# A change to a kernel

A Trainium2 kernel in raw Bass. Each change is traced through the code before it is run; then its result is given, and at the end why.

## The inputs

From the reference program:

~~~python
D_MODEL = 1024
BATCH = 1
SEQ = 128
DEPTH = 2
DEC_BATCH = 1
DEC_SEQ = 512
PAST_LEN = 128
GRID_W = 64
ROPE_THETA = 10000.0
EPS = 1e-6
Q_BLOCK = 128
N_BRANCH = 4
BRANCH_W = D_MODEL // 4
GDN_HEADS = 4
GDN_DK = BRANCH_W // GDN_HEADS
GDN_DV = BRANCH_W // GDN_HEADS
GDN_CHUNK = 64
CONV_K = 5
DIFF_HEADS = 4
DIFF_DV = BRANCH_W // DIFF_HEADS
DIFF_DQK = DIFF_DV // 2
SGU_GROUPS = 4
SGU_DIM = BRANCH_W // SGU_GROUPS
SPATIAL_CHUNK = 128
GQA_HEADS = 4
GQA_KV_HEADS = 2
GQA_DH = BRANCH_W // GQA_HEADS
N_GROUPS = 4
EXPERTS_PER_GROUP = 4
N_EXPERTS = N_GROUPS * EXPERTS_PER_GROUP
TOP_K_INNER = 2
D_EXPERT = D_MODEL // 4
IN_COLS = sum(IN_WIDTHS)
kernel_name = 'hybrid_diffusion_prefix_trunk'
~~~

The reference program's inputs, by name, type and shape:

~~~text
x_prompt: float32 [1, 128, 1024]
x_sample: float32 [1, 512, 1024]
state_gdn: float32 [1, 2, 2, 4, 64, 64]
cache_diff_k: float32 [1, 2, 128, 4, 64]
cache_diff_v: float32 [1, 2, 128, 4, 64]
cache_gqa_k: float32 [1, 2, 128, 2, 64]
cache_gqa_v: float32 [1, 2, 128, 2, 64]
c: float32 [1, 1024]
c_ctx: float32 [1024]
ada_w: float32 [2, 1024, 6144]
ada_b: float32 [2, 6144]
norm1: float32 [2, 1024]
norm2: float32 [2, 1024]
w_in: float32 [2, 1024, 6928]
gdn_conv: float32 [2, 5, 768]
gdn_a_log: float32 [2, 2, 4]
gdn_dt_bias: float32 [2, 2, 4]
gdn_norm: float32 [2, 64]
diff_lambda: float32 [2, 4, 32]
diff_norm: float32 [2, 64]
sgu_norm: float32 [2, 256]
sgu_ws: float32 [2, 4, 128, 128]
sgu_b: float32 [2, 4, 128]
gqa_qnorm: float32 [2, 64]
gqa_knorm: float32 [2, 64]
w_branch: float32 [2, 4, 256, 1024]
w_out: float32 [2, 1024, 1024]
moe_wg: float32 [2, 1024, 4]
moe_bg: float32 [2, 4]
moe_we: float32 [2, 1024, 16]
moe_be: float32 [2, 16]
moe_w1: float32 [2, 16, 1024, 256]
moe_w3: float32 [2, 16, 1024, 256]
moe_w2: float32 [2, 16, 256, 1024]
final_norm: float32 [1024]
~~~

## The kernel

This version passes the check below. Parts that the changes do not touch are left out, as marked.

~~~python
import math
from contextlib import ExitStack
import numpy as np
import concourse.bass as bass
from concourse import mybir
F32 = mybir.dt.float32
I32 = mybir.dt.int32
ALU = mybir.AluOpType
ACT = mybir.ActivationFunctionType
AX = mybir.AxisListType
P = 128
D = 1024
KD = D // P
DEPTH = 2
CTX, LAT = 128, 512
T = CTX + LAT
NT = T // P
EPS = 1e-6
GRID_W = 64
# ... lines 20 to 24 left out
CONV_OUT = CONV_IN - 2 * (CONV // 2)
QKV_COLS = NQKV * P
TOK_COLS = 2064
# ... lines 28 to 30 left out
HS = 64
HU = 36
MT = HU // 2
NS = 6
VISITS = HU // NS
PASSES = NS // 2
# ... lines 37 to 43 left out
def constants():
# ... lines 45 to 47 left out
    parts, at, where = [], 0, {}
# ... lines 49 to 51 left out
        where[name] = (at, a.shape[1])
# ... lines 53 to 70 left out
    row, col = (tok // GRID_W).astype(np.float32), (tok % GRID_W).astype(np.float32)
# ... lines 72 to 74 left out
        ar, ac = row[:, None] * inv[None, :], col[:, None] * inv[None, :]
# ... lines 76 to 82 left out
    put("row", np.tile(np.arange(HS), (P, 1)))
# ... lines 84 to 91 left out
    return np.ascontiguousarray(np.concatenate(parts, 1)), where, layer, ids
XT = 0
MODB = XT + KD * T
PTOK = MODB + 4 * D
MERGED = PTOK
OT = PTOK + NT * D
QPRE = PTOK + NT * TOK_COLS
OALL = QPRE + NQKV * CONV_IN
RING = OALL + NT * D
RING_WORDS = 12288
TMP = RING + RING_WORDS
ARENA = max(TMP + 2048, NS * 6144 + 6400)
class Own:
    def __init__(self, eng, sem):
        self.eng, self.sem, self.n = eng, sem, {}
    def tell(self, ins, sem):
        self.n[sem.name] = self.n.get(sem.name, 0) + 1
        ins.then_inc(sem, 1)
        self.eng.wait_ge(sem, self.n[sem.name])
    def link(self, ins):
        self.tell(ins, self.sem)
    def send(self, ins, sem):
        self.n[sem.name] = self.n.get(sem.name, 0) + 1
        ins.then_inc(sem, 1)
    def settle(self, sem):
        self.eng.wait_ge(sem, self.n[sem.name])
def build(nc, a, outs, where):
    ctx = ExitStack()
    ds = bass.ds
    with ctx:
# ... lines 122 to 128 stand in the diff
        slots = sb("slots", [P, NT * 2], I32)
        slot_cols = sb("slot_cols", [P, MT, 1], I32)
        slot_ids = slot_cols[:, :, :].rearrange("p j o -> p (j o)")
        wrow = sb("wrow", [P, HU + 1, 1], I32)
        slot_col = sb("slot_col", [P, NT * 2, 1], I32)
        psum = ctx.enter_context(nc.psum_tensor("psum", [P, 8, 512], F32))
        mod_rows = nc.dram_tensor("mod_rows", [DEPTH, 2, 6 * D], F32).ap()
        tok_rows = nc.dram_tensor("tok_rows", [T, D], F32).ap()
        y_rows = nc.dram_tensor("y_rows", [MT * P, D], F32).ap()
# ... lines 138 to 140 left out
        def c_(name):
            at, w = where[name]
            return consts[:, at:at + w]
        def ar(at, *shape):
            n = int(np.prod(shape))
            v = arena[:, at:at + n]
            if len(shape) == 2:
                v = v.rearrange("p (a b) -> p a b", b=shape[1])
            elif len(shape) == 3:
                v = v.rearrange("p (a b c) -> p a b c", b=shape[1], c=shape[2])
            return v
        def sm(at, *shape):
            n = int(np.prod(shape))
            v = small[:, at:at + n]
            if len(shape) == 2:
                v = v.rearrange("p (a b) -> p a b", b=shape[1])
            elif len(shape) == 3:
                v = v.rearrange("p (a b c) -> p a b c", b=shape[1], c=shape[2])
            return v
        def bank(i, n=1):
            return psum[:, i:i + n, :].rearrange("p a b -> p (a b)")
# ... lines 162 to 171 left out
        Q = {n: ctx.enter_context(nc.semaphore(n)) for n in "g0 g1 f0 f1 f2 f3 wa0 wa1 wa2 wa3 wa4 wa5 wb0 wb1 wb2 wb3 wb4 wb5".split()}
        q_sems = list(Q.values())
        assert [s.num for s in q_sems] == list(range(Q["g0"].num, Q["g0"].num + len(q_sems)))
# ... lines 175 to 181 left out
        def bc(v, shape, axis):
            return v.unsqueeze(axis).broadcast_to([P, *shape])
# ... lines 184 to 209 left out
        def ada_row(own, done, row, b, bias, gain):
            add = nc.vector.tensor_tensor(row, psum[:, b, 0:256], bias, ALU.add)
            if gain is None:
                own.tell(add, done)
            else:
                own.link(add)
                own.tell(nc.vector.scalar_tensor_tensor(row, row, 1.0, gain, ALU.add, ALU.mult), done)
        def store_ada(sp, layer, i0, n, src, sem):
            dst = mod_rows[ds(layer, 1), :, i0 * D:(i0 + n) * D].rearrange("a s (i c j) -> s c (a i) j", i=n, c=4)
            for st in range(2):
                sp.dma_start(dst[st], src[st:P:CT, :, :]).then_inc(sem, 16)
# ... lines 221 to 228 left out
                src = psum[:, b, 2 * i * P:2 * (i + 1) * P].rearrange("p (w c s) -> p s c w", w=2, c=4)[:, 0:2]
                own.send(nc.vector.tensor_copy(mcol[:, 2 * i:2 * i + 2, :].rearrange("p s (c w) -> p s c w", c=4), src), done)
        def row_of(layer, st, at):
# ... lines 232 to 238 stand in the diff
        W = {n: ctx.enter_context(nc.semaphore(n)) for n in "gl_ps gl_done gw0 gw1 gs0 gs1 gs2".split()}
        XF = sems("last", X_NAMES + "gain own_a own_v std done out")
        G = sems("gdn", "conv_in tiny_in own_a own_v own_p conv sig silu sq ssq sqrt qkn tr_ps tr_done ab_abs "
                        "ab_exp la gcol_ps gcols gexps g_ps kk_ps kq_ps gsub dt bt mm bs t_ps t_done u_ps x_new xt_half xt_new "
                        "xt0 x0_ps x0 g16_ps kk16_ps kk16 e16_in e16_out d16 lb_ps x16 picks ksqs_ps r_new y_ps y_done my_ps o_done kd st_ps s_new s_in s_out zero osig gt_ps gt_done grow_out dec_in")
        B = sems("att", "in_b in_ws osq oreduced ostd own_a own_v own_p sq rstd_in rstd qd_ready roped tr_ps tr_done ctx_out sc_ps "
                        "qstd mx e comb rl pt_ps pt_done o_ps o_done wt_ps wt_done vn z_ps z_done lam_e lam ssd sstd "
# ... lines 246 to 252 stand in the diff
        ptok = ar(PTOK, NT, TOK_COLS)
        qpre = ar(QPRE, NQKV, CONV_IN)
        slotN = ada_slot(OALL)
        rowsN, biasN, gainN = ar(OALL + 4096, 3, 256), ar(MODB, 3, 256), ar(TMP + 2048, 256)
        TW = -(-TOK_COLS // 5)
        tok_chunks = [(QKV_COLS + at, min(TW, TOK_COLS - at)) for at in range(0, TOK_COLS, TW)]
        chunks = tok_chunks[:1] + [(0, 512), (512, 256)] + tok_chunks[1:]
        items = []
        for n, (at, w) in enumerate(chunks):
# ... lines 262 to 284 left out
        def load_later_chunks(sp, S, layer):
# ... lines 286 to 296 left out
            sp.wait_ge(S["xm"], NT)
# ... lines 298 to 312 left out
        def turn_tile(pe, S, t):
            pe.wait_ge(S["xm"], t + 1)
# ... lines 315 to 355 left out
        def copy_turned(act, own, S, t):
            st = 0 if t == 0 else 1
# ... lines 358 to 371 left out
            own.tell(nc.vector.tensor_scalar(xm2[:, t % 2, :], h[:, t, :], rstd[:, t:t + 1], None, ALU.mult), S["xm"])
# ... lines 373 to 388 left out
        with nc.Block() as block:
            @block.sync
            def _(sp):
# ... lines 392 to 407 left out
                sp.wait_ge(PN["consts_in"], 16)
            @block.tensor
            def _(pe):
# ... lines 411 to 421 left out
            def _(act):
                own = Own(act, PN["own_a"])
                act.dma_start(consts[:, 0:P], a["consts"][:, 0:P]).then_inc(PN["ident_in"], 16)
                act.wait_ge(PN["cond_loaded"], 32)
                own.tell(nc.scalar.activation(ar(2 * KD, 2 * KD), ar(0, 2 * KD), ACT.Sigmoid), PN["sig"])
                act.wait_ge(PN["cond_ready"], 1)
# ... lines 428 to 434 stand in the diff
                for t in range(1, NT):
                    tile_std(own, PN, t, junkP)
                    if t >= 2:
# ... lines 438 to 441 left out
            def _(v):
                own = Own(v, PN["own_v"])
# ... lines 444 to 447 left out
                v.wait_ge(PN["sig"], 1)
# ... lines 449 to 494 left out
        def gate_evacuator(act, own, l, first):
            copied = [first]
            def evac(n):
                n = min(n, GITEMS)
                for i in range(copied[0], n):
# ... lines 500 to 503 left out
                    nc.scalar.activation(gout[:, i % 3, :], psum[:, gate_bank(i), 0:HT], ACT.Copy).then_inc(W["gl_done"], 1)
                copied[0] = max(copied[0], n)
            return evac
        for l in range(DEPTH):
            qkv = ar(MODB, NQKV, CONV_OUT)
            o_all = ar(OALL, NT, D)
            g0 = RING
# ... lines 511 to 531 left out
            sig = ar(TMP, 2, CONV_OUT)
# ... lines 533 to 581 left out
            with nc.Block() as block:
                @block.sync
                def _(sp):
# ... lines 585 to 608 left out
                def _(pe):
# ... lines 610 to 654 left out
                    for t in range(NT):
# ... lines 656 to 662 left out
                        for hh in range(H):
                            base, c = (hh % 2) * DK, hh // 2
                            kt = qkv[base:base + DK, 2 + c, pos(t):pos(t) + P]
                            ins = nc.tensor.matmul(psum[:, half_ + hh % 2, c * P:(c + 1) * P],
                                                   kt, kt, start=True, stop=True)
# ... lines 668 to 686 left out
                    for step in range(NT):
                        tiles = tiles_of(step)
                        Xt = Xts[step % 2]
                        for S_free, first, col in (("s_new", 0, 2), ("o_done", 2, 0)):
# ... lines 691 to 693 left out
                            for d, t in enumerate(tiles):
                                for hh in range(H):
                                    base, c = (hh % 2) * DK, hh // 2
                                    kt = qkv[base:base + DK, 2 + c, pos(t):pos(t) + P]
                                    other = qkv[base:base + DK, col + c, pos(t):pos(t) + P]
                                    ins = nc.tensor.matmul(psum[:, first + hh % 2, (2 * d + c) * P:(2 * d + c + 1) * P],
                                                           kt, other, start=True, stop=True)
# ... lines 701 to 771 left out
                        for d, t in enumerate(tiles):
# ... lines 773 to 776 left out
                            ins.then_inc(G["y_ps"], 1)
# ... lines 778 to 791 left out
                def _(act):
# ... lines 793 to 803 left out
                    for c in range(4):
# ... lines 805 to 809 left out
                        own.tell(nc.scalar.activation(sig[:, c % 2, :], bank(2 * (c % 2), 2)[:, 0:CONV_OUT], ACT.Sqrt,
                                                      bias=eps64_col if c < 2 else eps_col,
                                                      scale=float(DK) if c < 2 else 1.0), G["sqrt"])
# ... lines 813 to 844 left out
                    for step in range(NT):
# ... lines 846 to 870 left out
                        for d in range(2):
                            act.wait_ge(G["y_ps"], 2 * step + d + 1)
# ... lines 873 to 875 left out
                def _(v):
# ... lines 877 to 1013 left out
                def _(g):
# ... lines 1015 to 1018 left out
                    for c in range(NQKV):
                        g.wait_ge(G["sig"], c + 1)
# ... lines 1021 to 1036 left out
                    for step in range(NT):
# ... lines 1038 to 1053 left out
                        if step < NT - 1:
                            if step >= 1:
                                g.wait_ge(G["y_ps"], 2 * step)
# ... lines 1057 to 1112 left out
            with nc.Block() as block:
                @block.sync
                def _(sp):
# ... lines 1116 to 1140 left out
                def _(pe):
# ... lines 1142 to 1208 left out
                    def values(i):
                        t, j = att_items[i]
                        nkt = 1 if t == 0 else 5
                        pe.wait_ge(B["pt_done"], i + 1)
                        if i:
                            pe.wait_ge(B["o_done"], outs_of(i))
                        for k in range(nkt):
                            start, stop = k == 0, k == nkt - 1
                            if j < H:
                                val = (vcb if t and k == 0 else ptok[:, k, C_VB:C_VB + 256])[:, j * DK:(j + 1) * DK]
                                ins = nc.tensor.matmul(o_ps, PT[i % 2][:, k, :], val, start=start, stop=stop)
                            else:
                                val = vcd if t and k == 0 else ptok[:, k, C_VD:C_VD + 128]
                                for kv in range(2):
                                    rows = slice(kv * DK, (kv + 1) * DK)
                                    ins = nc.tensor.matmul(o2_ps[rows, :], val[:, rows], PT[(i - 1 + kv) % 2][:, k, :],
                                                           start=start, stop=stop)
                        ins.then_inc(B["o_ps"], 1)
# ... lines 1227 to 1240 left out
                def _(act):
# ... lines 1242 to 1300 left out
                def _(v):
# ... lines 1302 to 1416 left out
                def _(g):
# ... lines 1418 to 1463 left out
            biasM, gainM, rowsM = (ar(RING + 10368, 3, 256), ar(RING + 10368 + 768, 256), ar(RING + 10368 + 1024, 3, 256))
# ... lines 1465 to 1470 left out
            wtop = sm(266, NT, 2)
            e16 = sm(280, NT, 16)
            sel1, sel2, assign = sm(360, NT, 16), sm(440, NT, 16), sm(520, NT + 1, 16)
# ... lines 1474 to 1478 left out
            cmp_ = ar(TMP + D, HU, 16)
            over = ar(TMP + D, 16, MAXT)
            sums = ar(TMP + D, 16, 16)
            sel_slot = ar(TMP + D, 2, NT * 16)
            texp = ar(TMP + D + HU * 16, HU)
            beyond = ar(TMP + D + HU * 17, HU)
            same = ar(TMP + D + HU * 18, NS, VISITS - 1)
            by_stream = texp.rearrange("p (s v) -> p s v", s=NS)
            wge = ar(TMP + D + HU * 19, KD, 20)
            wges = [ar(TMP + D + HU * 19 + (st + 1) * 160, KD, 20) for st in range(2)]
            scale_f, shift_f = (ar(RING + 12160 + i * 16, 2, KD) for i in range(2))
            bias2 = ar(RING + 12192, 2, 20)
            shifted = ar(TMP + D + HU * 19 + 480, KD, 20)
            shift_sum = ar(TMP + D + HU * 19 + 640, 2, 20)
            ge = ar(RING, NT * 2, HU + 1)
# ... lines 1494 to 1499 stand in the diff
            waX = [Q[f"wa{i}"] for i in range(NS)]
            gX = [Q["g0"], Q["g1"]]
            unit_of = lambda u: (u % NS) * VISITS + u // NS
            column_of = lambda j: (j % PASSES) * VISITS + j // PASSES
            rows_of = lambda name: a[name].rearrange("l e (p k) n -> (l e p) (k n)", p=P)
            w1r, w3r, w2r = rows_of("moe_w1"), rows_of("moe_w3"), rows_of("moe_w2")
            def load_up(u, parts=(0, 1)):
                at = HU if u == 0 and l + 1 == DEPTH else unit_of(u)
                for i in parts:
                    rows = (w1r, w3r)[i]
                    nc.gpsimd.indirect_dma_start(
                        out=wup[u % NS][:, i * 2048:(i + 1) * 2048], out_offset=None, in_=rows,
                        in_offset=bass.IndirectOffsetOnAxis(ap=wrow[:, at, :], axis=0),
                        bounds_check=DEPTH * NE * P - 1, oob_is_err=False).then_inc(waX[u % NS], 16)
            def gather(j):
                nc.gpsimd.indirect_dma_start(
                    out=xg[:, j % 2, :], out_offset=None, in_=tok_rows,
                    in_offset=bass.IndirectOffsetOnAxis(ap=slot_cols[:, column_of(j), :], axis=0)).then_inc(gX[j % 2], 16)
            wdn = [ar(NS * 4096 + i * 2048, 2048) for i in range(NS)]
            xgT = ar(XB + 2048, 2, D)
            hid = sm(276, 256)
# ... lines 1521 to 1534 stand in the diff
                clear(sp, "att")
                def load_gates(i):
                    if i >= 3:
                        sp.wait_ge(M["sig"], PARTS * (i - 2))
# ... lines 1539 to 1549 left out
                def load_first_expert():
                    sp.wait_ge(M["out_ps"], 2 * NT)
                    for i, name in enumerate(("moe_w1", "moe_w3")):
                        sp.dma_start(wup[0][:, i * 2048:(i + 1) * 2048].rearrange("p (k n) -> p k n", k=KD),
                                     a[name][ds(l, 1), 0, :, :].rearrange("a (p k) n -> p (a k) n", p=P))\
                          .then_inc(M["early"], 16)
                def store_tokens(t):
                    sp.wait_ge(M["xm"], t + 1)
                    sp.dma_start(tok_rows[t * P:(t + 1) * P, :], xm5[:, t, :]).then_inc(M["stored"], 16)
# ... lines 1559 to 1565 left out
                for st in range(2):
                    sp.dma_start(modb[:, st, :], row_of(l, st, 2 * D)).then_inc(M["g1"], 16)
# ... lines 1568 to 1584 left out
                for dst, at in ((scale_f, 4 * D), (shift_f, 3 * D)):
                    for st in range(2):
                        src = mod_rows[ds(l, 1), st, at:at + D].rearrange("a (k p) -> p (a k)", p=P)
                        sp.dma_start(dst[:, st, :], src, allow_slow_non_contiguous=True).then_inc(M["w_in"], 16)
# ... lines 1589 to 1592 left out
                for j, (st, at) in enumerate(((0, 4), (1, 4), (0, 3), (1, 3))):
                    sp.dma_start(mod2[:, j, :], row_of(l, st, at * D)).then_inc(M["modb"], 16)
# ... lines 1595 to 1610 left out
                    load_ada(5)
                sp.wait_ge(M["row_done"], len(modulations))
                store_ada(sp, l, 5, 1, rowsM[:, 0:1, :], M["stored_mod"])
# ... lines 1614 to 1619 stand in the diff
                    sp.dma_start(fgain, a["final_norm"].partition_broadcast(P)).then_inc(X["gain"], 16)
# ... lines 1621 to 1629 stand in the diff
                        dst = outs["y_prompt"][0] if t == 0 else outs["y_sample"][0, (t - 1) * P:t * P, :]
                        sp.dma_start(dst, fout[:, t, :]).then_inc(X["out"], 16)
                    sp.wait_ge(X["out"], 16 * NT)
                else:
                    sp.wait_ge(X["fused"], 1)
                    load_chunk(sp, X, l + 1, 1)
# ... lines 1636 to 1641 stand in the diff
                        pe.wait_ge(M["tr_done"], t - 1)
                    for k in range(KD - 2):
                        ins = nc.tensor.transpose(bank(2 * (t % 2), 2)[:, k * P:(k + 1) * P],
                                                  o_all[:, t, k * P:(k + 1) * P], ident)
                    ins.then_inc(M["tr_ps"], 1)
                def branch_up(i):
                    n, c, f, half = gparts[i]
                    slot = (i // PARTS) % 4
                    if i % PARTS == 0:
                        pe.wait_ge(wM[slot], (32 if n == H - 1 else 16) * (i // PARTS // 4 + 1))
                        if n == H - 1:
                            pe.wait_ge(M["gqa_in"], 1)
# ... lines 1654 to 1659 left out
                def output(i):
# ... lines 1661 to 1663 left out
                    for k in range(KD):
                        if i == 0 and k % 4 == 0:
                            pe.wait_ge(M["sum"], len(gparts) - 4 * PARTS if k == 0 else len(gparts))
# ... lines 1667 to 1669 left out
                def turn_h(t):
                    pe.wait_ge(M["h_new"], 2 * t + 2)
                    if t >= 1:
                        pe.wait_ge(M["ht_done"], t)
                    for k in range(KD):
                        ins = nc.tensor.transpose(bank(2, 2)[:, k * P:(k + 1) * P], h[:, t, k * P:(k + 1) * P], ident)
                    ins.then_inc(M["ht_ps"], 1)
                def logits(t):
                    pe.wait_ge(M["ht_done"], t + 1)
# ... lines 1679 to 1682 left out
                    ins.then_inc(M["lg_ps"], 1)
# ... lines 1684 to 1713 left out
                pe.wait_ge(M["assign"], 1)
                totals = psum[:, 0, 0:(NT + 1) * 16]
                nc.tensor.matmul(totals, c_("before"), assign.rearrange("p t e -> p (t e)"), start=True, stop=False)
                for t in range(NT):
                    ins = nc.tensor.matmul(totals[:, (t + 1) * 16:], ones,
                                           assign[:, t, :].unsqueeze(1).broadcast_to([P, NT - t, 16]),
                                           start=False, stop=(t == NT - 1))
                ins.then_inc(M["rank_ps"], 1)
# ... lines 1722 to 1724 left out
                pe.wait_ge(M["one_hot"], 1)
                for kt in range(2 * NT):
                    of_half = id_unit[:, kt, :].rearrange("p (b f v) -> p f b v", b=PASSES, f=2)
                    for hf in range(2):
# ... lines 1729 to 1734 stand in the diff
                    turn_rows(rowsM[:, 1:3, :], 3).then_inc(M["cols_ps"], 1)
            def experts_tensor(pe):
                def turn(j):
                    pe.wait_ge(gX[j % 2], 16 * (j // 2 + 1))
                    if j >= 1:
                        pe.wait_ge(X["xt_done"], j)
                    for k in range(KD):
                        ins = nc.tensor.transpose(bank(0, 2)[:, k * P:(k + 1) * P], xg[:, j % 2, k * P:(k + 1) * P],
                                                  ident)
                    ins.then_inc(X["xt_ps"], 1)
                def up(j):
                    pe.wait_ge(X["xt_done"], j + 1)
                    for hf in range(2):
                        u = 2 * j + hf
                        pe.wait_ge(waX[u % NS], 32 * (u // NS + 1))
                    if j >= 2:
                        pe.wait_ge(X["ht_done"], j - 1)
                    for k in range(KD):
                        for hf in range(2):
                            w13 = wup[(2 * j + hf) % NS].rearrange("p (s k n) -> p s k n", s=2, k=KD)
                            c0 = k * P + hf * HS
                            ins = nc.tensor.matmul(psum[hf * HS:(hf + 1) * HS, 2 + j % 2, :], xgT[:, j % 2, c0:c0 + HS],
                                                   w13[:, :, k, :], start=(k == 0), stop=(k == KD - 1))
                    ins.then_inc(X["h_ps"], 1)
                def turn_hidden(j):
                    pe.wait_ge(X["hdn"], j + 1)
# ... lines 1761 to 1763 left out
                    ins.then_inc(X["ht_ps"], 1)
                def down(j):
                    pe.wait_ge(X["ht_done"], j + 1)
                    for hf in range(2):
                        u = 2 * j + hf
                        pe.wait_ge(wbX[u % NS], 16 * (u // NS + 1))
                    if j >= 2:
                        pe.wait_ge(X["y_v"], j - 1)
# ... lines 1772 to 1779 left out
                    ins.then_inc(X["y_ps"], 1)
# ... lines 1781 to 1792 left out
            def merge_scalar(act):
# ... lines 1794 to 1808 left out
                for t in range(NT):
                    act.wait_ge(M["h_new"], 2 * t + 2)
                    own.link(nc.scalar.activation(junk2, h[:, t, :], ACT.Square, accum_out=ss[:, t:t + 1]))
                    own.tell(nc.scalar.activation(rstd[:, t:t + 1], ss[:, t:t + 1], ACT.Sqrt, bias=eps_col,
                                                  scale=1.0 / D), M["std"])
                    if t < NT - 1:
                        act.wait_ge(M["ht_ps"], t + 1)
                        if t >= 2:
                            act.wait_ge(M["lg_ps"], t - 1)
                        own.tell(nc.scalar.activation(hT2[t % 2].rearrange("p k t -> p (k t)"), bank(2, 2), ACT.Copy),
                                 M["ht_done"])
                act.wait_ge(M["e_in"], 1)
                own.tell(nc.scalar.activation(m4, m4, ACT.Exp), M["e_out"])
                act.wait_ge(M["e2_in"], 1)
                own.tell(nc.scalar.activation(ee, ee, ACT.Exp), M["e2_out"])
            def experts_scalar(act):
                def evac_x(j):
                    act.wait_ge(X["xt_ps"], j + 1)
                    if j >= 2:
                        act.wait_ge(X["h_ps"], j - 1)
                    nc.scalar.activation(xgT[:, j % 2, :], bank(0, 2), ACT.Copy).then_inc(X["xt_done"], 1)
# ... lines 1830 to 1833 left out
                for j in range(MT + 1):
                    if j < MT:
                        act.wait_ge(X["h_ps"], j + 1)
                        if j >= 1:
                            act.wait_ge(X["hdn"], j)
                        nc.scalar.activation(sgx, psum[:, 2 + j % 2, 0:256], ACT.Silu).then_inc(X["sig"], 1)
                    if j == 0:
                        act.wait_ge(M["stored_mod"], 16 * stored_rows)
                    if j + 1 < MT:
                        evac_x(j + 1)
                    if j < MT:
                        act.wait_ge(X["ht_ps"], j + 1)
                        if j >= 1:
                            act.wait_ge(X["y_ps"], j)
                        nc.scalar.activation(hT, psum[:, 2 + j % 2, 0:256], ACT.Copy)\
                            .then_inc(X["ht_done"], 1)
                    if j >= 1:
                        act.wait_ge(X["y_v"], j)
                        for hf in range(2):
                            at = unit_of(2 * (j - 1) + hf) * HS
# ... lines 1854 to 1885 stand in the diff
            def merge_vector(v):
                own = Own(v, M["own_v"])
                vec, link = nc.vector, own.link
                own.send(vec.tensor_copy(oT[:, KD - 2:, :].rearrange("p k (t q) -> p t k q", t=NT),
                                         o_all[:, :, 768:].rearrange("p t (k q) -> p t k q", k=2)), M["gqa_in"])
                for i in range(len(gparts)):
                    v.wait_ge(M["sig"], i + 1)
                    v.wait_ge(M["up_ps"], i + 1)
                    if i >= 2:
                        v.wait_ge(M["sum"], i - 1)
                    own.send(vec.tensor_tensor(pr[:, i % 2, 0:HT], sg[:, i % 2, :], psum[:, 4 + i % 4, 0:HT],
                                               ALU.mult), M["prod"])
                link(vec.memset(assign[:, NT, :], 0.0))
                v.wait_ge(M["g1"], 32)
                v.wait_ge(M["h_in"], 16)
                v.wait_ge(M["sum"], len(gparts))
# ... lines 1902 to 1906 left out
                def shift_rows(t):
                    own.tell(vec.tensor_tensor(xm5[:, t, :].rearrange("p (k q) -> p q k", k=KD),
                                               xnat.rearrange("p (q k) -> p q k", k=KD),
                                               mod2[:, 2 if t == 0 else 3, :].rearrange("p (q k) -> p q k", k=KD),
                                               ALU.add), M["xm"])
# ... lines 1912 to 1927 left out
                v.wait_ge(M["lg_ps"], NT - 1)
# ... lines 1929 to 1932 left out
                v.wait_ge(M["ht_ps"], NT)
                own.tell(vec.tensor_copy(hT2[(NT - 1) % 2].rearrange("p k t -> p (k t)"), bank(2, 2)), M["ht_done"])
                scale_rows(NT - 1)
                v.wait_ge(M["lg_ps"], NT)
# ... lines 1937 to 1949 left out
                own.tell(vec.tensor_tensor(m4, gl, bc(gmax, [NT, 4], 2), ALU.subtract), M["e_in"])
# ... lines 1951 to 1957 left out
                own.tell(vec.tensor_tensor(assign[:, 0:NT, :], sel1, sel2, ALU.add), M["assign"])
                own.tell(vec.tensor_tensor(ee, v2, v1, ALU.subtract), M["e2_in"])
                shift_rows(NT - 1)
                v.wait_ge(M["e_out"], 1)
                link(vec.tensor_reduce(gsum, m4, AX.X, ALU.add))
                v.wait_ge(M["rank_ps"], 1)
# ... lines 1964 to 1970 left out
                link(vec.tensor_tensor(cmp_, bc(c_("tile_no"), [HU, 16], 2), bc(cum, [HU, 16], 1), ALU.is_ge))
                link(vec.tensor_reduce(texp, cmp_, AX.X, ALU.add))
                link(vec.tensor_scalar(beyond, texp, float(NE), None, ALU.is_ge))
                link(vec.tensor_tensor(same, by_stream[:, :, 1:], by_stream[:, :, 0:VISITS - 1], ALU.is_equal))
                link(vec.tensor_scalar(texp, texp, float(P), lrow, ALU.mult, ALU.add))
                link(vec.scalar_tensor_tensor(texp, beyond, float(2 * DEPTH * NE * P), texp, ALU.mult, ALU.add))
                link(vec.scalar_tensor_tensor(by_stream[:, :, 1:], same, float(2 * DEPTH * NE * P), by_stream[:, :, 1:],
                                              ALU.mult, ALU.add))
                own.tell(vec.tensor_copy(wrow[:, 0:HU, 0], texp), M["wrow"])
                link(vec.tensor_tensor(base, cum, tiles_e, ALU.subtract))
                link(vec.tensor_scalar(base, base, float(HS), None, ALU.mult))
                link(vec.tensor_tensor(slot_f, psum[:, 0, 0:NT * 16].rearrange("p (t e) -> p t e", t=NT),
                                       bc(base, [NT, 16], 1), ALU.add))
                link(vec.tensor_tensor(sel_slot, sel12, bc(slot_f.rearrange("p t e -> p (t e)"), [2, NT * 16], 1),
                                       ALU.mult))
                link(vec.tensor_reduce(stile, sel_slot.rearrange("p k (t e) -> p (k t) e", e=16), AX.X, ALU.add))
                link(vec.tensor_tensor(ge, bc(stile, [NT * 2, HU + 1], 2), bc(c_("units"), [NT * 2, HU + 1], 1),
                                       ALU.is_ge))
                link(vec.tensor_reduce(unit, ge[:, :, 1:], AX.X, ALU.add))
                link(vec.scalar_tensor_tensor(place, unit, -float(HS), stile, ALU.mult, ALU.add))
                link(vec.tensor_tensor(in_row, bc(place, [NT * 2, HS], 2), bc(c_("row"), [NT * 2, HS], 1), ALU.is_equal))
                link(vec.tensor_tensor(in_unit, ge[:, :, 0:HU], ge[:, :, 1:], ALU.subtract))
                for k in range(2):
                    q = slice(k * NT, (k + 1) * NT)
                    ins = vec.tensor_tensor(id_unit[:, q, :], in_unit[:, q, :], bc(c_("tok"), [NT, HU], 2), ALU.mult)
                    link(ins) if k == 0 else own.tell(ins, M["one_hot"])
                if l + 1 == DEPTH:
                    link(vec.tensor_tensor(first_up, texp[:, 0:1], lrow, ALU.is_equal))
                    link(vec.scalar_tensor_tensor(first_up, first_up, float(2 * DEPTH * NE * P), texp[:, 0:1],
                                                  ALU.mult, ALU.add))
                    own.tell(vec.tensor_copy(wrow[:, HU:, 0], first_up), M["wrow"])
                v.wait_ge(M["e2_out"], 1)
                link(vec.tensor_scalar(v1, ee, 1.0, None, ALU.add))
                link(vec.tensor_tensor(v1, v1, gsum, ALU.mult))
# ... lines 2005 to 2014 stand in the diff
                    ada_row(own, M["row_done"], rowsM[:, r, :], bank_of_row[r], biasM[:, r, :], gainM if r == 2 else None)
                if l + 1 < DEPTH:
                    v.wait_ge(M["cols_ps"], 1)
                    copy_cols(own, 3, M["cols"])
# ... lines 2019 to 2029 stand in the diff
                        if j >= 1:
                            v.wait_ge(X["ht_ps"], j)
                        vec.tensor_tensor(hid.rearrange("p (k q) -> p q k", k=2),
# ... lines 2033 to 2051 stand in the diff
                    own.tell(vec.scalar_tensor_tensor(fout[:, t, :], h[:, t, :], rstd[:, t:t + 1], fgain,
                                                      ALU.mult, ALU.mult), X["done"])
                if last:
                    v.wait_ge(X["gain"], 16)
# ... lines 2056 to 2070 left out
            def merge_gpsimd(g):
                own = Own(g, M["own_p"])
                for i, (n, c, f, half) in enumerate(gparts):
                    g.wait_ge(M["prod"], i + 1)
                    dst = mT[:, 4 * c + f, half * HT:(half + 1) * HT]
                    if n == 0:
                        own.send(nc.gpsimd.tensor_copy(dst, pr[:, i % 2, 0:HT]), M["sum"])
                    else:
                        g.wait_ge(M["sum"], i - PARTS + 1)
                        own.send(nc.gpsimd.tensor_tensor(dst, dst, pr[:, i % 2, 0:HT], ALU.add), M["sum"])
                g.wait_ge(M["w_in"], 16 * 9)
                for st in range(2):
                    own.send(nc.gpsimd.tensor_tensor(wges[st], wge, bc(scale_f[:, st, :], [KD, 20], 2), ALU.mult),
                             M["scaled"])
                for st in range(2):
# ... lines 2086 to 2090 left out
                g.wait_ge(M["wrow"], 1)
# ... lines 2092 to 2096 left out
                g.wait_ge(M["slots"], 1)
                g.wait_ge(M["mod_ps"], 2)
                g.wait_ge(M["stored"], 16 * NT)
# ... lines 2100 to 2102 left out
                else:
                    g.wait_ge(M["wrow"], 2)
                    g.wait_ge(M["early"], 32)
                    load_up(0)
                gather(1)
            def experts_gpsimd(g):
                def load_down(u):
                    if u >= NS:
                        g.wait_ge(X["y_ps"], (u - NS) // 2 + 1)
                    nc.gpsimd.indirect_dma_start(
                        out=wdn[u % NS], out_offset=None, in_=w2r,
                        in_offset=bass.IndirectOffsetOnAxis(ap=wrow[:, unit_of(u), :], axis=0),
                        bounds_check=DEPTH * NE * P - 1, oob_is_err=False).then_inc(wbX[u % NS], 16)
                g.wait_ge(M["mod_ps"], 2 * len(modulations))
                for u in range(2, HU + 2):
                    if u % 2 == 0 and u >= 4 and u // 2 < MT:
                        g.wait_ge(X["xt_ps"], u // 2 - 1)
                        gather(u // 2)
                    if u < HU:
                        if u >= NS:
                            g.wait_ge(X["h_ps"], (u - NS) // 2 + 1)
                        load_up(u)
                    load_down(u - 2)
# ... lines 2126 to 2138 stand in the diff
                @block.sync
                def _(sp):
                    merge_sync(sp)
                    experts_sync(sp)
                @block.tensor
                def _(pe):
# ... lines 2145 to 2147 left out
                def _(act):
# ... lines 2149 to 2151 left out
                def _(v):
# ... lines 2153 to 2155 left out
                def _(g):
# ... lines 2157 to 2162 left out
_OUTS = [('y_prompt', (1, CTX, D)), ('y_sample', (1, LAT, D)), ('state', (1, DEPTH, 2, H, DK, DK)),
         ('dk', (1, DEPTH, CTX, H, DK)), ('dv', (1, DEPTH, CTX, H, DK)),
         ('gk', (1, DEPTH, CTX, 2, DK)), ('gv', (1, DEPTH, CTX, 2, DK))]
def kernel(**inputs):
# ... lines 2167 to 2169 left out
    table, where, layer, ids = constants()
    arrays, args = {}, {}
    given = {name: np.ascontiguousarray(inputs[name]) for name in _INS}
    given.update(consts=table, layer_consts=layer, ids=ids)
# ... lines 2174 to 2180 left out
~~~

## The check

Each version is built for the chip and then run in the instruction-level simulator with its race detector on. The run must end, and the outputs must be finite and agree with the reference within bounds. A version can fail by a data race, a semaphore race, a deadlock, NaN or inf, wrong values, a read of memory that it has not written, or a refusal by the build. The simulator fills memory that was never written with NaN and refuses most reads of bytes that still belong to an earlier tile.

## Change 1, to the kernel above

~~~diff
--- before.py
+++ after.py
@@ -122,7 +122,8 @@
         def sb(name, shape, dt=F32):
             return ctx.enter_context(nc.sbuf_tensor(name, shape, dt))
         h = sb("h", [P, NT, D])
-        consts = sb("consts", [P, sum(w for _, w in where.values())])
+        CONST_WORDS = sum(w for _, w in where.values())
+        consts = sb("consts", [P, max(CONST_WORDS, P + 3 * D)])
         cond = sb("cond", [P, KD, CT])
         arena = sb("arena", [P, ARENA])
         small = sb("small", [P, 788])
@@ -232,7 +233,7 @@
             return mod_rows[ds(layer, 1), st, at:at + D].rearrange("a n -> (a n)").partition_broadcast(P)
         N_NAMES = ("h_out gate_w w0 w1 w2 own_a own_v std xm nt_ps nt_done proj_ps evac_a evac_v aw rows_in mod_ps "
                    "row_done stored_mod ")
-        X_NAMES = "f1 st0 st1 xt_ps xt_done h_ps sig hdn ht_ps ht_done y_ps y_v g2 fused "
+        X_NAMES = "st0 st1 xt_ps xt_done h_ps sig hdn ht_ps ht_done y_ps y_v g2 fused "
         PN = sems("first", N_NAMES + "ctx_in lat_in ident_in consts_in cond_loaded sig cond_ready aw0 aw1 aw2 aw3 rows0_in mod0_ps row0_done "
                            "cols_ps cols")
         XN = sems("next", N_NAMES + X_NAMES)
@@ -246,7 +247,7 @@
                         "vss")
         M = sems("merge", "lg0 lg1 lg2 h_in wo g1 wa0 wa1 wa2 wa3 own_a own_v own_p tr_ps tr_done sig up_ps prod sum "
                           "out_ps gprod w_in scaled modb aw0 aw1 aw2 aw3 rows_in mod_ps row_done stored_mod cols_ps cols h_new std ht_ps "
-                          "ht_done lg_ps gqa_in early xm stored e_in e_out e2_in e2_out assign rank_ps wrow one_hot map_ps slots")
+                          "ht_done lg_ps gqa_in early xm stored e_in e_out e2_in e2_out assign rank_ps wrow one_hot map_ps slots w_hot wmap_ps")
         modb = ar(MODB, 4, D)
         xt = ar(XT, KD, T)
         xm2 = ar(TMP, 2, D)
@@ -428,7 +429,7 @@
                 act.wait_ge(PN["ctx_in"], 16)
                 tile_std(own, PN, 0, junkP)
                 act.wait_ge(awP[3], 16)
-                act.dma_start(consts[:, P:], a["consts"][:, P:]).then_inc(PN["consts_in"], 16)
+                act.dma_start(consts[:, P:CONST_WORDS], a["consts"][:, P:]).then_inc(PN["consts_in"], 16)
                 act.wait_ge(PN["cols"], 2)
                 copy_turned(act, own, PN, 0)
                 act.wait_ge(PN["lat_in"], 16)
@@ -1494,6 +1495,9 @@
             in_row = ar(RING + 384, NT * 2, HS)
             in_unit = ar(RING + 1024, NT * 2, HU)
             id_unit = ar(RING + 1408, NT * 2, HU)
+            w_unit = ar(RING, NT * 2, HU)
+            slot_w, slot_ctx = sm(60, MT), sm(80, MT)
+            g2l, g2d, g2s = (consts[:, P + i * D:P + (i + 1) * D] for i in range(3))
             wup = [ar(i * 4096, 4096) for i in range(NS)]
             XB = NS * 6144
             xg = ar(XB, 2, D)
@@ -1521,14 +1525,14 @@
             hT = ar(XB + 4096, 256)
             sgx = sm(532, 256)
             yv = ar(XB + 4352, 2, D)
-            fin = [ar(QPRE + i * D, D) for i in range(8)]
-            g2b = ar(PTOK + 4 * TOK_COLS, 2, D)
+            fin = [ar(PTOK + 4 * TOK_COLS + i * D, D) for i in range(10)]
             fjunk, fout, fgain = ar(PTOK, D), ar(PTOK + D, NT, D), ar(PTOK + 6 * D, D)
             wbX = [Q[f"wb{i}"] for i in range(NS)]
             last = l == DEPTH - 1
             X = XF if last else XN
             stX = [X["st0"], X["st1"]]
-            fX = [Q["f0"], Q["f1"], Q["f2"], Q["f3"]]
+            fX = [Q["f0"], Q["f1"], Q["f2"], Q["f3"], Q["g0"]]
+            fin_count = lambda t: 32 if t < 4 else 16 * (MT // 2) + 32
             def merge_sync(sp):
                 gates_stored(sp, l, GITEMS)
                 sp.wait_ge(B["ctx_out"], 64)
@@ -1614,6 +1618,11 @@
                 sp.wait_ge(M["stored"], 16 * NT)
             def experts_sync(sp):
                 sp.wait_ge(M["stored_mod"], 16 * stored_rows)
+                sp.wait_ge(M["wrow"], 1)
+                sp.wait_ge(M["one_hot"], 1)
+                sp.wait_ge(X["xt_ps"], 1)
+                for st, row in ((1, g2l), (0, g2d)):
+                    sp.dma_start(row, row_of(l, st, 5 * D)).then_inc(X["g2"], 16)
                 sp.wait_ge(X["h_ps"], MT - 1)
                 clear(sp, "merge")
                 if last:
@@ -1621,9 +1630,6 @@
                 else:
                     sp.wait_ge(X["y_ps"], MT - 1)
                     load_chunk(sp, X, l + 1, 0)
-                sp.wait_ge(X["h_ps"], MT)
-                for st in range(2):
-                    sp.dma_start(g2b[:, st, :], row_of(l, st, 5 * D)).then_inc(X["g2"], 16)
                 if last:
                     for t in range(NT):
                         sp.wait_ge(X["done"], t + 1)
@@ -1636,6 +1642,8 @@
                     load_chunk(sp, X, l + 1, 2)
                     sp.wait_ge(X["fused"], NT)
                     load_later_chunks(sp, X, l + 1)
+                    sp.dma_start(consts[:, P:CONST_WORDS], a["consts"][:, P:]).then_inc(X["g2"], 16)
+                    sp.wait_ge(X["g2"], 48)
             def merge_tensor(pe):
                 def turn(t):
                     if t >= 2:
@@ -1729,6 +1737,13 @@
                         ins = nc.tensor.matmul(psum[hf * HS:(hf + 1) * HS, 1, 0:MT], in_row[:, kt, :], of_half[:, hf],
                                                start=(kt == 0), stop=(kt == 2 * NT - 1))
                 ins.then_inc(M["map_ps"], 1)
+                pe.wait_ge(M["w_hot"], 1)
+                for kt in range(2 * NT):
+                    of_half = w_unit[:, kt, :].rearrange("p (b f v) -> p f b v", b=PASSES, f=2)
+                    for hf in range(2):
+                        ins = nc.tensor.matmul(psum[hf * HS:(hf + 1) * HS, 5, 128:128 + MT], in_row[:, kt, :], of_half[:, hf],
+                                               start=(kt == 0), stop=(kt == 2 * NT - 1))
+                ins.then_inc(M["wmap_ps"], 1)
                 if l + 1 < DEPTH:
                     modulation(5)
                     pe.wait_ge(M["row_done"], 3)
@@ -1854,32 +1869,21 @@
                             act.dma_start(y_rows[at:at + HS, :], yv[hf * HS:(hf + 1) * HS, (j - 1) % 2, :])\
                                .then_inc(stX[(j - 1) % 2], 16)
                 own = Own(act, X["own_a"])
-                def weigh(t):
-                    f1 = fin[2 * (t % 4)]
-                    act.wait_ge(fX[t % 4], 32 * (t // 4 + 1))
-                    own.send(nc.scalar.activation(f1, f1, ACT.Copy, scale=wtop[:, t, 0:1]), X["f1"])
                 def std_of(t):
                     act.wait_ge(X["fused"], t + 1)
                     if not last and t >= 2:
                         act.wait_ge(X["nt_ps"], t - 1)
                     tile_std(own, X, t, fjunk if last else xm2[:, t % 2, :])
                 own.link(nc.scalar.activation(ss[:, 0:1], eps_col, ACT.Sqrt))
-                weigh(0)
-                weigh(1)
                 if last:
                     for t in range(NT):
                         std_of(t)
-                        if t + 2 < NT:
-                            weigh(t + 2)
                 else:
                     std_of(0)
-                    weigh(2)
                     copy_turned(act, own, X, 0)
                     std_of(1)
                     for t in range(2, NT):
                         std_of(t)
-                        if t + 1 < NT:
-                            weigh(t + 1)
                         copy_turned(act, own, X, t - 1)
                     copy_turned(act, own, X, NT - 1)
                     copy_even(act, own, X)
@@ -2005,10 +2009,17 @@
                 link(vec.reciprocal(v1, v1))
                 link(vec.tensor_copy(wtop[:, :, 0], v1))
                 link(vec.tensor_tensor(wtop[:, :, 1], v1, ee, ALU.mult))
+                for k in range(2):
+                    q = slice(k * NT, (k + 1) * NT)
+                    ins = vec.tensor_tensor(w_unit[:, q, :], in_unit[:, q, :], bc(wtop[:, :, k], [NT, HU], 2), ALU.mult)
+                    link(ins) if k == 0 else own.tell(ins, M["w_hot"])
                 v.wait_ge(M["map_ps"], 1)
                 own.tell(vec.tensor_copy(slot_ids, psum[:, 1, 0:MT]), M["slots"])
                 link(vec.tensor_copy(slots[:, :], stile))
                 link(vec.tensor_copy(slot_col[:, :, 0], slots[:, :]))
+                link(vec.tensor_scalar(slot_ctx, psum[:, 1, 0:MT], float(CTX), None, ALU.is_lt))
+                v.wait_ge(M["wmap_ps"], 1)
+                link(vec.tensor_copy(slot_w, psum[:, 5, 128:128 + MT]))
                 v.wait_ge(M["rows_in"], 16 * (12 if l + 1 < DEPTH else 4))
                 for r in range(len(modulations)):
                     v.wait_ge(M["mod_ps"], 2 * r + 2)
@@ -2019,11 +2030,17 @@
                     own.settle(M["cols"])
             def experts_vector(v):
                 vec = nc.vector
+                own = Own(v, X["own_v"])
+                def gate_slots(j):
+                    at = column_of(j)
+                    own.link(vec.scalar_tensor_tensor(g2s, g2d, slot_ctx[:, at:at + 1], g2l, ALU.mult, ALU.add))
                 def store_y(j):
+                    at = column_of(j)
                     v.wait_ge(X["y_ps"], j + 1)
                     if j >= 2:
                         v.wait_ge(stX[j % 2], 32 * (j // 2))
-                    vec.tensor_copy(yv[:, j % 2, :], bank(4 + 2 * (j % 2), 2)).then_inc(X["y_v"], 1)
+                    own.tell(vec.scalar_tensor_tensor(yv[:, j % 2, :], bank(4 + 2 * (j % 2), 2), slot_w[:, at:at + 1], g2s,
+                                                      ALU.mult, ALU.mult), X["y_v"])
                 for j in range(MT + 1):
                     if j < MT:
                         v.wait_ge(X["sig"], j + 1)
@@ -2033,19 +2050,18 @@
                                           sgx.rearrange("p (q k) -> p q k", k=2),
                                           psum[:, 2 + j % 2, 256:512].rearrange("p (q k) -> p q k", k=2), ALU.mult)\
                             .then_inc(X["hdn"], 1)
+                    if j == 0:
+                        v.wait_ge(X["g2"], 32)
+                        own.link(vec.tensor_tensor(g2d, g2d, g2l, ALU.subtract))
                     if j >= 1:
                         store_y(j - 1)
-                v.wait_ge(X["g2"], 32)
-                own = Own(v, X["own_v"])
+                    if j < MT:
+                        gate_slots(j)
                 def mix(t):
-                    f1, f2 = fin[2 * (t % 4)], fin[2 * (t % 4) + 1]
-                    v.wait_ge(fX[t % 4], 32 * (t // 4 + 1))
-                    v.wait_ge(X["f1"], t + 1)
-                    own.link(vec.scalar_tensor_tensor(f1, f2, wtop[:, t, 1:2], f1, ALU.mult, ALU.add))
+                    v.wait_ge(fX[t], fin_count(t))
+                    own.link(vec.tensor_tensor(h[:, t, :], h[:, t, :], fin[2 * t], ALU.add))
                 def add_in(t):
-                    f1 = fin[2 * (t % 4)]
-                    own.link(vec.tensor_tensor(f1, f1, g2b[:, 0 if t == 0 else 1, :], ALU.mult))
-                    own.tell(vec.tensor_tensor(h[:, t, :], h[:, t, :], f1, ALU.add), X["fused"])
+                    own.tell(vec.tensor_tensor(h[:, t, :], h[:, t, :], fin[2 * t + 1], ALU.add), X["fused"])
                 def final_rows(t):
                     v.wait_ge(X["std"], t + 1)
                     own.link(vec.reciprocal(rstd[:, t:t + 1], rstd[:, t:t + 1]))
@@ -2126,13 +2142,11 @@
                 for b in range(2):
                     g.wait_ge(stX[b], 32 * (MT // 2))
                 for t in range(NT):
-                    if t == 4:
-                        g.wait_ge(X["fused"], 1)
                     for k in range(2):
                         nc.gpsimd.indirect_dma_start(
-                            out=fin[2 * (t % 4) + k], out_offset=None, in_=y_rows,
+                            out=fin[2 * t + k], out_offset=None, in_=y_rows,
                             in_offset=bass.IndirectOffsetOnAxis(ap=slot_col[:, k * NT + t, :], axis=0))\
-                            .then_inc(fX[t % 4], 16)
+                            .then_inc(fX[t], 16)
                 g.wait_ge(X["fused"], NT)
                 forget(g, "gathers")
             with nc.Block() as block:
~~~

### Trace

**Step 1, hunks in order.**
- `consts` widens to at least P + 3·D = 3200 words, and `CONST_WORDS` is named.
- `X_NAMES` loses `f1`. `M` gains `w_hot` and `wmap_ps`.
- The preamble load is bounded to `consts[:, P:CONST_WORDS]`.
- New views: `w_unit` at RING (10×36 words), `slot_w` and `slot_ctx` in `small`, and `g2l`, `g2d`, `g2s` over `consts[:, P:]`.
- `fin` becomes ten rows at PTOK + 4·TOK_COLS, `g2b` goes, and `fX` gains `Q["g0"]` with `fin_count`.
- Sync loads the two gate rows early, drops its `h_ps` MT wait, and reloads `consts` on a non-last layer.
- TensorE adds 20 matmuls into bank 5, columns 128 to 145.
- ScalarE loses `weigh`.
- VectorE writes `w_unit`, `slot_ctx` and `slot_w`, scales in `store_y`, and only adds in `mix` and `add_in`.
- GpSimd drops the `fused` wait at t == 4.

**Step 2, space.** ARENA is at least 6·6144 + 6400 = 43264 words, or 173056 B. `h` is 20480, `small` 3152 and `consts` 12800 at its floor. `cond` is 1024 if CT is 32, and the four index tensors total 300. The sum is 210812 B. The Trainium skill's SBUF page gives about 208 KiB usable, 212992 B, so about 2 KiB remains over the printed tensors. Lines 138 to 140 are left out.

**Step 3, addresses.** XT takes 5120 words, so MODB = 5120, PTOK = 9216 and QPRE = 9216 + 5·2064 = 19536. OALL = 19536 + 6·CONV_IN and RING = OALL + 5120 = 24656 + 6·CONV_IN. CONV_IN is left out. Two segments of 128 and 512 tokens, each padded by 2 on both sides, give 648 and RING = 28544. A cross-check: `biasM` starts at RING + 10368 = 38912, exactly the end of `xg` at XB + 2048 = 36864 + 2048. The layout therefore points to 28544. A shared pad of 2 would give 28532, barely different.

**Step 4, `fin` and g0.** `fin` covers 17472 to 27712: part of wup slot 4, wup slot 5, wdn 0, and part of wdn 1. The gathers follow `g.wait_ge(stX[b], 32 * (MT // 2))`, so every y row is stored and every expert matmul is finished. `fout` ends at 15360 and `fgain` at 16384, below it. Semaphore g0 gets nine even gathers, 144, then 32 more: `16 * (MT // 2) + 32` = 176. Both tile-4 gathers are required, and f0 to f3 each reach 32. No wait is met by a partial set. With ten distinct rows, the removed `fused` wait had no remaining buffer to guard.

**Step 5, gate rows in `consts`.** Do any constant reads follow the overwrite? Sync waits for `wrow`, `one_hot` and `xt_ps` ≥ 1. The first transpose follows gather 0, and TensorE reaches it after all of `merge_tensor`. The ident columns 0 to 127 stay. The printed `c_` reads ("before", "tile_no", "units", "row", "tok") precede `one_hot`. The homes of `eps_col` and `lrow` are in lines left out. The reload follows `fused` NT, so `g2s` has no reader left, and `sp.wait_ge(X["g2"], 48)` finishes it.

**Step 6, VectorE arithmetic.** `g2d` becomes context minus latent, and `g2s = g2d*slot_ctx + g2l` selects the gate by token id below 128. `store_y` multiplies by `slot_w` and `g2s`. One PSUM tensor input is legal. `gate_slots(j)` runs after `store_y(j-1)`, so `g2s` is not replaced early, and `own.link` and `own.tell` order the same-engine chain. `slot_w` uses the same `column_of(j)` index as the gather. Both weighted rows are then added to `h`. The arithmetic agrees with the old sum.

**Step 7, bank 5.** The new group writes psum[..., 5, 128:146] in two partition halves, with start at kt 0. VectorE reads it after `wmap_ps`. `down(0)` reuses bank 5 only after `hdn`, which VectorE gives after reading `slot_w`. Whether `bank_of_row` names bank 5 is left out.

**Step 8, who next writes `w_unit` and `in_row`?** `w_unit` occupies 28544 to 28904 and `in_row` 28928 to 29568. `wdn[i]` starts at 24576 + 2048·i, so `wdn[1]` is 26624 to 28672 and `wdn[2]` 28672 to 30720. `wdn[1]` covers the first 128 words of `w_unit`: kt 0, 1, 2 and part of 3. `wdn[2]` covers the rest and `in_row`.

TensorE reads these in the loop after `pe.wait_ge(M["w_hot"], 1)` and announces the end with `ins.then_inc(M["wmap_ps"], 1)`. The only printed waiter on it is VectorE, before `slot_w`.

**Step 9, GpSimd by hand on layer 0.** It passes `M["slots"]`, then `g.wait_ge(M["mod_ps"], 2 * len(modulations))`. TensorE issues `modulation(5)` after the new matmuls in this layer, so the last `mod_ps` increment follows them. Matmuls complete in program order on TensorE. Layer 0 is ordered.

**Step 10, GpSimd on layer 1.** Here `if l + 1 < DEPTH` is false, so nothing modulating follows the map. `rows_in` expects 16·4 against 12, which indicates one modulation, and the wait is `mod_ps` ≥ 2. The earlier `g.wait_ge(M["mod_ps"], 2)` already had it. The printed tail of `merge_tensor` holds no modulation for this layer, so both increments precede the map.

The other printed waits before the loop are `prod`, `sum`, `w_in`, `wrow` 1 and 2, `early` 32, `stored` and `slots`. VectorE tells `slots` after `w_hot` and `map_ps`, but before it waits for `wmap_ps`. None carries the end of the weight matmuls.

Loop: u = 2 does `load_up(2)` and `load_down(0)`, writing 24576 to 26624, clear. u = 3 does `load_up(3)` and `load_down(1)`, writing 26624 to 28672, with no wait because u < NS and u is odd. u = 4 first waits `X["xt_ps"]` ≥ 1, which follows the matmuls, so `load_down(2)` is ordered. Only `load_down(1)` escapes.

**Step 11, was it guarded before?** The old tenant of those bytes, `ge`, was read only by VectorE before `slots`, and `id_unit` and `in_row` were read by the map, which `slots` covers through `map_ps`. The new reader falls outside that chain. The DMA's delay may let the matmuls win in practice, but program distance on different engines is no ordering.

**Step 12, forecast.** The fault expected first is the layer-1 DMA into `wdn[1]`, unordered with TensorE's reads of `w_unit` at 28544 to 28672. Wrong values would follow only if the DMA actually lands first. Hidden placements (`eps_col`, `bank_of_row`, `small` offsets) remain lesser risks. The race detector should report a data race.

Verdict before the run: it fails with a data race (chance of passing: 12 in 100).

### Result

The version failed with a data race.

~~~text
RaceCondition: Single-core race (core 0)
WRITE(arena) without proper synchronization with prior op READ(arena) which is PE instruction #6353, but this WRITE is only synchronized with PE instructions through #6352. The current op is SDMA packets on SWDGE queue 0 (qPoolDynamic) engines 0,1,2,3,4,5,6,7,8,9,10,11,12,13,14,15 (#147 on engine 0).
Prior Instruction I-16086 :  PE Matmult wait:S[a53]>=1 out=[dt.float32@psum_set+2688:[[4096, 64], [1, 18]]] in=[dt.float32@arena_set+28544:[[43264, 128], [12, 3], [1, 6]], dt.float32@arena_set+28928:[[43264, 128], [1, 64]]] start_tensor_calc=True stop_tensor_calc=False tile_size=(128, 64) tile_position=(0, 0) 
Current Instruction I-18359 :  PL DMACopy out=[dt.float32@arena_set+26624:[[43264, 128], [1, 2048]]] in=[dt.float32@in_moe_w2_set:[[2048, 4096], [1, 2048]], dt.int32@wrow_set+6:[[37, 128], [1, 1]], R[Pool_val_4095_18357]] queue=qPoolDynamic mode=Copy oob_is_err=False cce_op=AluOpType.bypass single_packet=False ant_dge_precooked=False  update:S[wb1]+=16
~~~

## Trying a fix

Step 10 found this: the message's write at 26624 on `wb1` is layer 1's `load_down(1)`, and its read at 28544 is a weight matmul on `w_unit`. GpSimd must wait for `wmap_ps` before the download loop; a wait there leaves the earlier gathers and `load_up(0)` alone.

~~~diff
--- before.py
+++ after.py
@@ -2131,4 +2131,5 @@
                         bounds_check=DEPTH * NE * P - 1, oob_is_err=False).then_inc(wbX[u % NS], 16)
                 g.wait_ge(M["mod_ps"], 2 * len(modulations))
+                g.wait_ge(M["wmap_ps"], 1)
                 for u in range(2, HU + 2):
                     if u % 2 == 0 and u >= 4 and u // 2 < MT:
~~~

The last weight matmul raises `wmap_ps`, so every later download follows all reads of `w_unit` and `in_row`. No cycle arises: `w_hot` needs nothing from this loop. The clear of the merge semaphores follows `h_ps` 17, which needs uploads issued after the wait. The left-out homes of `eps_col` and the `small` neighbours of `slot_w` remain risks, as does the last layer's tail, but the same code has likely already run in layer 0. Chance of passing: 86 in 100.

The patched version failed with a data race.

~~~text
PsumBankConflict: PSUM bank conflict (core 0): PE WRITE(psum) and the earlier DVE READ(psum) both use PSUM bank 1, partitions 0-31, and nothing orders them: the earlier instruction is DVE instruction #1699 and engine PE is only synchronized with DVE instructions through #1696. Two engines may not access one 2048-byte PSUM bank within the same 32-partition quadrant at the same time, reads included and whether or not their bytes overlap (here partitions 0-127 on DVE and 0-127 on PE): the bank is one single-ported RAM per partition and the hardware does not arbitrate. On trn2 the NEFF runs to completion and NRT reports TRAINIUM_NC_ERROR_TYPE_PSUM_COLLISION (NRT_EXEC_COMPLETED_WITH_ERR, code 1004), a colliding read can return corrupted data and a colliding Activation or DVE write is mostly dropped; measured for every pairing of a PE write, an Activation read or write and a DVE read or write in one block, clean across quadrants and across banks. Order the two with a semaphore wait, or put them on different banks. (neuron-cc's scheduler fences such pairs, in a pass concourse does not run; 
~~~

### A second try, on top of the first

The first race is gone and another that it hid shows; the message is cut after its advice. VectorE instruction 1699 reads PSUM bank 1, and TensorE is ordered only through 1696. The printed order fits: the `slot_ids` copy that tells `slots` is 1696, the `slots` and `slot_col` copies are 1697 and 1698, and the change's `slot_ctx` comparison is 1699. `slots` releases gather 0, whose semaphore lets `turn(0)` transpose into `bank(0, 2)`, so columns 4 to 7 write bank 1. Layer 0 is likely protected by the `row_done` wait after the map; layer 1 lacks it. `slots` must follow both reads. Moving the telling copy last also keeps `stile` read before `slot_ctx` is written. The bank 5 read needs nothing: `down(0)` follows `hdn`.

~~~diff
--- before.py
+++ after.py
@@ -2015,8 +2015,8 @@
                     link(ins) if k == 0 else own.tell(ins, M["w_hot"])
                 v.wait_ge(M["map_ps"], 1)
-                own.tell(vec.tensor_copy(slot_ids, psum[:, 1, 0:MT]), M["slots"])
                 link(vec.tensor_copy(slots[:, :], stile))
                 link(vec.tensor_copy(slot_col[:, :, 0], slots[:, :]))
                 link(vec.tensor_scalar(slot_ctx, psum[:, 1, 0:MT], float(CTX), None, ALU.is_lt))
+                own.tell(vec.tensor_copy(slot_ids, psum[:, 1, 0:MT]), M["slots"])
                 v.wait_ge(M["wmap_ps"], 1)
                 link(vec.tensor_copy(slot_w, psum[:, 5, 128:128 + MT]))
~~~

Each linked instruction finishes before the next starts, so `slots` now implies that both bank 1 reads are over before any gather, and hence before `turn(0)`. Counts and addresses are unchanged, and the three instructions moved ahead wait on nothing that GpSimd gives, so no deadlock is added. What remains is the rest of the layer-1 expert phase and the final rows, which the run has not yet reached; their buffers, gate rows and counts match the trace. Chance of passing: 85 in 100.

The patched version passed the check.

The passing run confirms both orders together: the first wait alone left the bank 1 conflict, and the second hunk was not run alone. Both faults are cured in the simulator; a chip was not tried.

The new wait also holds `load_up(2)` and `load_down(0)`, which touch no word of `w_unit`; before `load_down(1)` it would do. Gather 0 now follows three more VectorE instructions.

"`slots` must follow both reads" is too strong: `slot_ctx` could be taken from `slot_ids` in SBUF. "The same code has likely already run in layer 0" is false of the `if last` branches. The `row_done` protection of layer 0 rests partly on left-out lines. Where the try writes "columns 4 to 7", the transposes with `k` from 4 to 7 are meant, which fill columns 512 to 1023.

## Why change 1 failed

The first rule is in the message: a write must be synchronized with the earlier read. Before the change these bytes held `ge`, which VectorE finished before `slots`.

The second fault falls under the Trainium skill's PSUM page: two engines may not use one bank and quadrant at once, even on different columns. Before the change, VectorE's last read of the map was the copy that tells `slots`.

A run on a chip can give wrong results, depending on timing: the Trainium skill's architecture page calls unsynced concurrent access to the same memory a real hazard.

The trace in hindsight. Step 10 decided it, with step 8's overlap. Recounted: 28544, 26624 to 28672, 128 shared words, 43264 arena words, g0 at 144 + 32 = 176, and, on step 2's assumptions about `cond` and `consts`, 210812 B all hold.

The result settles step 3's guess at CONV_IN (28544 confirmed). Steps 5 and 7 leave `eps_col`, `lrow` and `bank_of_row` to left-out lines; step 2 leaves lines 138 to 140. The patched version, with the same gate rows and bank 5, gives no complaint about them in the simulator.

Omitted: steps 6 and 7 never test the late `slot_ctx` read of bank 1 against `turn(0)`. The run after the first try stopped on that pair.

To carry over. When a change adds reads after a semaphore that already releases another engine to refill the area, in SBUF or in a PSUM bank, check that some wait of that engine carries the end of the new reads, for each layer's branch and each early trip without a wait.
